# MoE expert phase: bank assignment of the scattered output and the order of hidden-turn, gather and evacuation steps on Act, DVE and PE

A Trainium2 kernel in raw Bass, reviewed for correctness before it was run.

## The reference

~~~python
import jax, jax.numpy as jnp
from jax import lax
import numpy as np
D_MODEL = 1024
BATCH = 1
SEQ = 256
DEPTH = 2
GRID_W = 64
CTX_LEN = 256
N_MIXERS = 3
HEAD_DIM = 64
N_HEADS = D_MODEL // HEAD_DIM
MLA_Q_LORA = 3 * D_MODEL // 8
MLA_KV_LORA = D_MODEL // 4
MLA_QK_NOPE = 64
MLA_QK_ROPE = 32
MLA_V_DIM = 64
SWA_KV_HEADS = N_HEADS // 4
SWA_WINDOW = 128
GA_KV_HEADS = N_HEADS // 2
Q_BLOCK = 128
D_FF = ((8 * D_MODEL // 3 + 127) // 128) * 128
N_EXPERTS = 8
TOP_K = 2
EXPERT_FF = D_FF // 2
ROPE_THETA = 10000.0
NORM_EPS = 1e-6
NEG_INF = -1e30
kernel_name = "hybrid_mla_swa_axialgqa_moe_dit"
def _rmsnorm(x, g):
    xf = x.astype(jnp.float32)
    y = xf * lax.rsqrt(jnp.mean(xf * xf, axis=-1, keepdims=True) + NORM_EPS)
    return (y * g.astype(jnp.float32)).astype(x.dtype)
def _modulate(h, shift, scale):
    return h * (1 + scale) + shift
def _axial_rope_tables(rows_n, rot_dim):
    n_freq = rot_dim // 4
    inv = ROPE_THETA ** (-jnp.arange(n_freq, dtype=jnp.float32) / n_freq)
    rows = jnp.broadcast_to(jnp.arange(rows_n, dtype=jnp.float32)[:, None], (rows_n, GRID_W)).reshape(-1)
    cols = jnp.broadcast_to(jnp.arange(GRID_W, dtype=jnp.float32)[None, :], (rows_n, GRID_W)).reshape(-1)
    ang = jnp.concatenate([rows[:, None] * inv, cols[:, None] * inv], axis=-1)
    return jnp.cos(ang), jnp.sin(ang)
def _rope(x, cos, sin):
    half = x.shape[-1] // 2
    xf = x.astype(jnp.float32)
    x1, x2 = xf[..., :half], xf[..., half:]
    cs = cos[None, :, None, :]
    sn = sin[None, :, None, :]
    return jnp.concatenate([x1 * cs - x2 * sn, x2 * cs + x1 * sn], axis=-1).astype(x.dtype)
def _softmax_attend(q, ks, vs, masks, sink):
    scores = []
    for k, m in zip(ks, masks):
        s = jnp.einsum('bqhgd,bkhd->bhgqk', q, k).astype(jnp.float32)
        if m is not None:
            s = jnp.where(m, s, NEG_INF)
        scores.append(s)
    lens = [s.shape[-1] for s in scores]
    if sink is not None:
        sk = sink.astype(jnp.float32)[None, :, :, None, None]
        scores.append(jnp.broadcast_to(sk, scores[0].shape[:-1] + (1,)))
    p = jax.nn.softmax(jnp.concatenate(scores, axis=-1), axis=-1)
    out = 0
    off = 0
    for v, n in zip(vs, lens):
        out = out + jnp.einsum('bhgqk,bkhd->bqhgd', p[..., off:off + n].astype(v.dtype), v)
        off += n
    return out
def _dense_blocks(q, k_l, v_l, k_c, v_c):
    b, s, hkv, g, dk = q.shape
    nb = s // Q_BLOCK
    qb = jnp.moveaxis(q.reshape(b, nb, Q_BLOCK, hkv, g, dk), 1, 0)
    ob = lax.map(lambda qi: _softmax_attend(qi, (k_l, k_c), (v_l, v_c), (None, None), None), qb)
    return jnp.moveaxis(ob, 0, 1).reshape(b, s, hkv, g, -1)
def _window_blocks(q, k_l, v_l, k_c, v_c, sink):
    b, s, hkv, g, dk = q.shape
    nb = s // Q_BLOCK
    def bands(t):
        tp = jnp.pad(t, ((0, 0), (Q_BLOCK, Q_BLOCK), (0, 0), (0, 0))).reshape(b, nb + 2, Q_BLOCK, hkv, -1)
        band = jnp.concatenate([tp[:, :-2], tp[:, 1:-1], tp[:, 2:]], axis=2)
        return jnp.moveaxis(band, 1, 0)
    qpos = jnp.arange(s).reshape(nb, Q_BLOCK)
    kpos = jnp.arange(nb)[:, None] * Q_BLOCK - Q_BLOCK + jnp.arange(3 * Q_BLOCK)[None, :]
    inside = (kpos >= 0) & (kpos < s)
    valid = (jnp.abs(qpos[:, :, None] - kpos[:, None, :]) <= SWA_WINDOW) & inside[:, None, :]
    qb = jnp.moveaxis(q.reshape(b, nb, Q_BLOCK, hkv, g, dk), 1, 0)
    ob = lax.map(lambda a: _softmax_attend(a[0], (a[1], k_c), (a[2], v_c), (a[3], None), sink),
                 (qb, bands(k_l), bands(v_l), valid))
    return jnp.moveaxis(ob, 0, 1).reshape(b, s, hkv, g, -1)
def _mla(h_l, h_c, w_dq, q_norm_g, w_uq, w_dkv, kv_norm_g, w_ukv, w_o, cos, sin, need_ctx):
    def project(h, rotate):
        b, l, _ = h.shape
        q = (_rmsnorm(h @ w_dq, q_norm_g) @ w_uq).reshape(b, l, N_HEADS, MLA_QK_NOPE + MLA_QK_ROPE)
        q_nope, q_rope = q[..., :MLA_QK_NOPE], q[..., MLA_QK_NOPE:]
        kv_a = h @ w_dkv
        c_kv = _rmsnorm(kv_a[..., :MLA_KV_LORA], kv_norm_g)
        k_rope = kv_a[..., MLA_KV_LORA:][:, :, None, :]
        if rotate:
            q_rope = _rope(q_rope, cos, sin)
            k_rope = _rope(k_rope, cos, sin)
        kv = (c_kv @ w_ukv).reshape(b, l, N_HEADS, MLA_QK_NOPE + MLA_V_DIM)
        k = jnp.concatenate([kv[..., :MLA_QK_NOPE],
                             jnp.broadcast_to(k_rope, (b, l, N_HEADS, MLA_QK_ROPE))], axis=-1)
        v = kv[..., MLA_QK_NOPE:]
        q = jnp.concatenate([q_nope, q_rope], axis=-1) * (MLA_QK_NOPE + MLA_QK_ROPE) ** -0.5
        return q[:, :, :, None, :], k, v
    b, s, _ = h_l.shape
    q_l, k_l, v_l = project(h_l, True)
    q_c, k_c, v_c = project(h_c, False)
    y_l = _dense_blocks(q_l, k_l, v_l, k_c, v_c).reshape(b, s, -1) @ w_o
    y_c = None
    if need_ctx:
        o_c = _softmax_attend(q_c, (k_c,), (v_c,), (None,), None)
        y_c = o_c.reshape(b, h_c.shape[1], -1) @ w_o
    return y_l, y_c
def _gqa_project(h, w_qkv, n_kv, q_norm_g, k_norm_g, cos, sin, rotate):
    b, l, _ = h.shape
    nq = N_HEADS * HEAD_DIM
    nk = n_kv * HEAD_DIM
    qkv = h @ w_qkv
    q = qkv[..., :nq].reshape(b, l, N_HEADS, HEAD_DIM)
    k = qkv[..., nq:nq + nk].reshape(b, l, n_kv, HEAD_DIM)
    v = qkv[..., nq + nk:].reshape(b, l, n_kv, HEAD_DIM)
    if q_norm_g is not None:
        q = _rmsnorm(q, q_norm_g)
        k = _rmsnorm(k, k_norm_g)
    if rotate:
        q = _rope(q, cos, sin)
        k = _rope(k, cos, sin)
    q = (q * HEAD_DIM ** -0.5).reshape(b, l, n_kv, N_HEADS // n_kv, HEAD_DIM)
    return q, k, v
def _swa(h_l, h_c, w_qkv, sinks, w_o, cos, sin, need_ctx):
    b, s, _ = h_l.shape
    sink = sinks.reshape(SWA_KV_HEADS, N_HEADS // SWA_KV_HEADS)
    q_l, k_l, v_l = _gqa_project(h_l, w_qkv, SWA_KV_HEADS, None, None, cos, sin, True)
    q_c, k_c, v_c = _gqa_project(h_c, w_qkv, SWA_KV_HEADS, None, None, cos, sin, False)
    y_l = _window_blocks(q_l, k_l, v_l, k_c, v_c, sink).reshape(b, s, -1) @ w_o
    y_c = None
    if need_ctx:
        o_c = _softmax_attend(q_c, (k_c,), (v_c,), (None,), sink)
        y_c = o_c.reshape(b, h_c.shape[1], -1) @ w_o
    return y_l, y_c
def _axial_gqa(h_l, h_c, w_qkv, q_norm_g, k_norm_g, w_o, cos, sin, need_ctx):
    b, s, _ = h_l.shape
    q_l, k_l, v_l = _gqa_project(h_l, w_qkv, GA_KV_HEADS, q_norm_g, k_norm_g, cos, sin, True)
    q_c, k_c, v_c = _gqa_project(h_c, w_qkv, GA_KV_HEADS, q_norm_g, k_norm_g, cos, sin, False)
    y_l = _dense_blocks(q_l, k_l, v_l, k_c, v_c).reshape(b, s, -1) @ w_o
    y_c = None
    if need_ctx:
        o_c = _softmax_attend(q_c, (k_c,), (v_c,), (None,), None)
        y_c = o_c.reshape(b, h_c.shape[1], -1) @ w_o
    return y_l, y_c
def _swiglu(t, w_gate_up, w_down):
    gu = t @ w_gate_up
    f = w_down.shape[0]
    return (jax.nn.silu(gu[..., :f]) * gu[..., f:]) @ w_down
def _moe(t, router_w, router_b, w_gate_up, w_down):
    logits = (t @ router_w).astype(jnp.float32) + router_b.astype(jnp.float32)
    top_v, top_i = lax.top_k(logits, TOP_K)
    gates = jax.nn.softmax(top_v, axis=-1)
    combine = jnp.sum(jax.nn.one_hot(top_i, N_EXPERTS, dtype=jnp.float32) * gates[..., None], axis=-2)
    y = jnp.zeros_like(t)
    for e in range(N_EXPERTS):
        y = y + combine[:, e:e + 1].astype(t.dtype) * _swiglu(t, w_gate_up[e], w_down[e])
    return y
def setup_inputs(seed: int = 0) -> dict:
    key = jax.random.key(seed)
    ks = iter(jax.random.split(key, 40))
    n_a = len(range(0, DEPTH, N_MIXERS))
    n_b = len(range(1, DEPTH, N_MIXERS))
    n_c = len(range(2, DEPTH, N_MIXERS))
    n_dense = len(range(0, DEPTH, 2))
    n_moe = len(range(1, DEPTH, 2))
    d = D_MODEL
    attn = N_HEADS * HEAD_DIM
    def rn(shape, std=1.0):
        return jax.random.normal(next(ks), shape, jnp.float32) * std
    def w(shape, fan_in, gain=1.0):
        return rn(shape, gain * fan_in ** -0.5)
    def g(shape):
        return 1.0 + rn(shape, 0.05)
    return {
        "x": rn((BATCH, SEQ, d)),
        "c": rn((BATCH, d)),
        "ctx": rn((BATCH, CTX_LEN, d)),
        "c_ctx": rn((d,)),
        "ada_w": w((DEPTH, d, 6 * d), d, 0.5),
        "ada_b": rn((DEPTH, 6 * d), 0.02),
        "norm_g": g((DEPTH, 2, d)),
        "final_norm_g": g((d,)),
        "mla_w_dq": w((n_a, d, MLA_Q_LORA), d),
        "mla_q_norm_g": g((n_a, MLA_Q_LORA)),
        "mla_w_uq": w((n_a, MLA_Q_LORA, N_HEADS * (MLA_QK_NOPE + MLA_QK_ROPE)), MLA_Q_LORA),
        "mla_w_dkv": w((n_a, d, MLA_KV_LORA + MLA_QK_ROPE), d),
        "mla_kv_norm_g": g((n_a, MLA_KV_LORA)),
        "mla_w_ukv": w((n_a, MLA_KV_LORA, N_HEADS * (MLA_QK_NOPE + MLA_V_DIM)), MLA_KV_LORA),
        "mla_w_o": w((n_a, N_HEADS * MLA_V_DIM, d), N_HEADS * MLA_V_DIM),
        "swa_w_qkv": w((n_b, d, (N_HEADS + 2 * SWA_KV_HEADS) * HEAD_DIM), d),
        "swa_sinks": rn((n_b, N_HEADS), 0.5),
        "swa_w_o": w((n_b, attn, d), attn),
        "ga_w_qkv": w((n_c, d, (N_HEADS + 2 * GA_KV_HEADS) * HEAD_DIM), d),
        "ga_q_norm_g": g((n_c, HEAD_DIM)),
        "ga_k_norm_g": g((n_c, HEAD_DIM)),
        "ga_w_o": w((n_c, attn, d), attn),
        "ffn_w_gate_up": w((n_dense, d, 2 * D_FF), d),
        "ffn_w_down": w((n_dense, D_FF, d), D_FF),
        "moe_router_w": w((n_moe, d, N_EXPERTS), d),
        "moe_router_b": rn((n_moe, N_EXPERTS), 0.01),
        "moe_w_gate_up": w((n_moe, N_EXPERTS, d, 2 * EXPERT_FF), d),
        "moe_w_down": w((n_moe, N_EXPERTS, EXPERT_FF, d), EXPERT_FF),
    }
def reference(x, c, ctx, c_ctx, ada_w, ada_b, norm_g, final_norm_g,
              mla_w_dq, mla_q_norm_g, mla_w_uq, mla_w_dkv, mla_kv_norm_g, mla_w_ukv, mla_w_o,
              swa_w_qkv, swa_sinks, swa_w_o,
              ga_w_qkv, ga_q_norm_g, ga_k_norm_g, ga_w_o,
              ffn_w_gate_up, ffn_w_down,
              moe_router_w, moe_router_b, moe_w_gate_up, moe_w_down):
    b, s, d = x.shape
    n_lat = b * s
    rows_n = s // GRID_W
    cos_mla, sin_mla = _axial_rope_tables(rows_n, MLA_QK_ROPE)
    cos_h, sin_h = _axial_rope_tables(rows_n, HEAD_DIM)
    sc = jax.nn.silu(c)
    scc = jax.nn.silu(c_ctx)
    for i in range(DEPTH):
        need_ctx = i < DEPTH - 1
        mod_l = (sc @ ada_w[i] + ada_b[i]).reshape(b, 6, 1, d)
        mod_c = (scc @ ada_w[i] + ada_b[i]).reshape(6, d)
        h_l = _modulate(_rmsnorm(x, norm_g[i, 0]), mod_l[:, 0], mod_l[:, 1])
        h_c = _modulate(_rmsnorm(ctx, norm_g[i, 0]), mod_c[0], mod_c[1])
        kind, j = i % N_MIXERS, i // N_MIXERS
        if kind == 0:
            y_l, y_c = _mla(h_l, h_c, mla_w_dq[j], mla_q_norm_g[j], mla_w_uq[j], mla_w_dkv[j],
                            mla_kv_norm_g[j], mla_w_ukv[j], mla_w_o[j], cos_mla, sin_mla, need_ctx)
        elif kind == 1:
            y_l, y_c = _swa(h_l, h_c, swa_w_qkv[j], swa_sinks[j], swa_w_o[j], cos_h, sin_h, need_ctx)
        else:
            y_l, y_c = _axial_gqa(h_l, h_c, ga_w_qkv[j], ga_q_norm_g[j], ga_k_norm_g[j], ga_w_o[j],
                                  cos_h, sin_h, need_ctx)
        x = x + mod_l[:, 2] * y_l
        if need_ctx:
            ctx = ctx + mod_c[2] * y_c
        h_l = _modulate(_rmsnorm(x, norm_g[i, 1]), mod_l[:, 3], mod_l[:, 4])
        tokens = h_l.reshape(n_lat, d)
        if need_ctx:
            h_c = _modulate(_rmsnorm(ctx, norm_g[i, 1]), mod_c[3], mod_c[4])
            tokens = jnp.concatenate([tokens, h_c.reshape(-1, d)], axis=0)
        f = i // 2
        if i % 2 == 0:
            out = _swiglu(tokens, ffn_w_gate_up[f], ffn_w_down[f])
        else:
            out = _moe(tokens, moe_router_w[f], moe_router_b[f], moe_w_gate_up[f], moe_w_down[f])
        x = x + mod_l[:, 5] * out[:n_lat].reshape(b, s, d)
        if need_ctx:
            ctx = ctx + mod_c[5] * out[n_lat:].reshape(ctx.shape)
    return _rmsnorm(x, final_norm_g)
_drawn_inputs = setup_inputs
def setup_inputs(seed=0):
    import zlib
    import numpy as np
    out = dict(_drawn_inputs(seed))
    spreads = {}
    factors = {'mla_q_norm_g': 8.0, 'mla_kv_norm_g': 7.35, 'swa_sinks': 64.0, 'moe_router_b': 23.072}
    for name, (base, spread) in spreads.items():
        noise = np.random.default_rng([zlib.crc32(name.encode()), seed]).standard_normal(out[name].shape)
        drawn = base * np.exp(spread * noise) if base else spread * noise
        out[name] = __import__('jax').numpy.asarray(drawn.astype(out[name].dtype))
    for name, factor in factors.items():
        out[name] = (out[name] * factor).astype(out[name].dtype)
    return out
~~~

## The kernel before

This version passed the check below.

Parts that the change does not touch are left out, as marked.

~~~python
import numpy as np
import concourse.bass as bass
from concourse import mybir
from contextlib import ExitStack
D = 1024
T = 512
TL = 256
GRID_W = 64
H = 16
HD = 64
QL, KVL, NOPE, ROPE = 384, 256, 64, 32
QKD = NOPE + ROPE
DFF = 2816
NEXP, EFF = 8, 1408
EPS = 1e-6
NEG = -1e30
P = 128
KC = D // P
NMOD = 6 * KC
SLOTS = 3
ONE = 1
SLOT = 2304
ADA_W = 256
ADA_FIRST = 8
ADA_TILES = 6 * D // ADA_W
GROUPS = ((0, 6, (3, 3, 2)), (6, 5, (2, 2, 2, 2)))
# ... lines 27 to 37 left out
ITEMS = ffn_items()
NITEMS = len(ITEMS)
# ... lines 40 to 42 left out
DONE_BY_ITEM = [0]
for _kind, _g, _k, _f, _m in ITEMS:
    DONE_BY_ITEM.append(DONE_BY_ITEM[-1] + (1 if _kind == "up" else _k))
PER_EXP = DONE_BY_ITEM[-1]
HALF_EXP = DONE_BY_ITEM[NITEMS // 2]
# ... lines 48 to 54 left out
ADA_MLA = ADA_TILES - ADA_FIRST
assert ADA_MLA == H and BASE_FFN0 % SLOTS == 0 and BASE_KV1 % SLOTS == 0 and BASE_FFN1 % SLOTS == 0
Q_SLOT = 2
ROWS_A = {"norm_g": (0, 32), "final_g": (32, 8), "q_norm_g": (40, 3), "kv_norm_g": (43, 2),
          "c": (45, 8), "c_ctx": (53, 8), "ada_b0": (61, NMOD)}
NROWS_A = 61 + NMOD
def build(nc, x, c, ctx_x, c_ctx, ada_w, ada_b, norm_g, final_g, w_dq, q_norm_g, w_uq, w_dkv, kv_norm_g,
# ... lines 62 to 64 left out
    ALU, ACT, AX = mybir.AluOpType, mybir.ActivationFunctionType, mybir.AxisListType
    stack = ExitStack()
    with stack:
# ... lines 68 to 75 left out
        def sem(name):
            return stack.enter_context(nc.semaphore(name))
# ... lines 78 to 231 left out
        B = [stack.enter_context(nc.psum_tensor(f"bank{i}", [P, 512], f32)) for i in range(8)]
        ADA_BANK = B[7]
# ... lines 234 to 275 left out
        wo = [{s: sem(f"wo{i}_{s}") for s in ("done", "added")} for i in range(2)]
        ff = {s: sem(f"ffn_{s}") for s in ("pe", "silu", "hid", "hid_hi", "hid_lo", "added")}
        s_kv1 = sem("kv1_done")
        s_kf = sem("k1_f32")
# ... lines 280 to 296 left out
        mo = {s: sem(f"moe_{s}") for s in ("rank", "tok_turned", "tok", "fits", "pick", "put_tok", "put_turned",
                                           "put_hi", "put_lo", "gathered", "xg", "pe", "silu", "hid", "hid_turned",
                                           "hid_hi",
                                           "hid_lo", "y_hi", "y_lo", "scattered", "weighted", "added")}
        s_sel = sem("selected")
        s_oT = sem("out_turned")
# ... lines 303 to 306 left out
        from_one += [ad["lo"], ad["lo"], ad["mm"]]
        from_one += [mo[k] for k in ("pe", "hid", "hid_lo", "y_lo")]
        from_one += [ff[k] for k in ("pe", "hid", "hid_lo", "added")]
        K_BANKS = (5, 2)
        LAT, CTX = slice(0, TL), slice(TL, T)
        HALVES = (LAT, CTX)
        def norms_of(layer, which):
            return gain[layer][:, which], (lambda kc, v: mod[layer][:, 24 * which + kc, v:v + 1])
        def used(n):
            if n < BASE_PROJ0:
                return ada_first_mm, n + 1
            if n < BASE_WO0:
                return s_pj, (2, 3, 6)[n - BASE_PROJ0]
            if n < BASE_FFN0:
                return wo[0]["done"], sum(WO_COLS_0[:n - BASE_WO0 + 1]) // P
            if n < BASE_KV1:
                e, s = divmod(n - BASE_FFN0, NITEMS)
                return ff["pe"], ONE + e * PER_EXP + DONE_BY_ITEM[s + 1]
            if n < BASE_WO1:
                return s_kv1, 2 * (n - BASE_KV1 + 1)
            return wo[1]["done"], sum(WO_COLS_1[:n - BASE_WO1 + 1]) // P
        AUX = (0, 1, 2, 0)
        AUX_WIDE = (3, 4, 3, 4)
        OUT_WIDE = (0, 1, 2, 5)
        GATHERS = ((tok_hi, xg_hi, 0), (tok_hi, xg_hi, 4), (tok_lo, xg_lo, 0), (tok_lo, xg_lo, 4))
        def y_runs(m, k):
            cut = min(max(4 - m, 0), k)
            return [r for r in ((3, m * P, 0, cut), (4, max(m - 4, 0) * P, cut, k - cut)) if r[3]]
        block = stack.enter_context(nc.Block())
        @block.sync
        def _(sp):
            def load(dst, src, s):
                sp.dma_start(dst, src).then_inc(s, 16)
            def row_chunks(a):
                return a.rearrange("(r p) -> r p", p=P)
            load(ident[:, :], k_ident, s_id)
            for name, src in (("norm_g", norm_g.rearrange("a b (r p) -> (a b r) p", p=P)),
                              ("final_g", row_chunks(final_g)), ("q_norm_g", row_chunks(q_norm_g[0])),
# ... lines 345 to 426 left out
        def _(pool):
# ... lines 428 to 442 left out
            def hidden(q, e_gu, f, k, nt):
# ... lines 444 to 448 left out
                pool.tensor_tensor(hid_lo[:, f, 0:nt], hid[:, b, 0:nt], hid_hi[:, f, 0:nt].bitcast(f32),
                                   ALU.subtract).then_inc(q["hid_lo"], 1)
            def ffn(q, e, nt):
                for gr, (f0, nf, parts) in enumerate(GROUPS):
# ... lines 453 to 476 left out
            def moe_hidden(e, n):
                for k in range(11):
# ... lines 479 to 482 left out
                    pool.tensor_tensor(sh_lo[:, k, 0:n], s_hid[:, k % 2, 0:n], sh_hi[:, k, 0:n].bitcast(f32),
                                       ALU.subtract).then_inc(mo["hid_lo"], 1)
            pool.wait_ge(mo["fits"], 2)
            with pool.Fori(0, NEXP) as e:
# ... lines 487 to 489 left out
        def _(act):
# ... lines 491 to 548 left out
            for kc in range(1, KC, 2):
                act.wait_ge(s_xT, kc + 1)
                act.copy(x_t[:, kc, :], B[2 + kc % 4][:, :]).then_inc(s_xc1, 1)
            def x_ready(kc):
                act.wait_ge(s_xc1 if kc % 2 else s_xc, kc // 2 + 1)
# ... lines 554 to 674 left out
            def x_after_wo(layer):
                return lambda kc: act.wait_ge(wo[layer]["added"], KC if layer else kc + 1)
            def ffn_split(q, e, s, base):
                slot = s % SLOTS
                act.wait_ge(raw_full[slot], e * (32 * NITEMS // SLOTS) + 32 * (base // SLOTS + s // SLOTS + 1))
                act.wait_ge(q["pe"], ONE + e * PER_EXP + DONE_BY_ITEM[s - 2])
                act.copy(w_hi[:, slot, 0:item_size(ITEMS[s % NITEMS])],
                         raw[:, slot, 0:item_size(ITEMS[s % NITEMS])]).then_inc(split_hi, 1)
            def ffn_body(q, e, base, nt, last, tail, with_ada):
                for s, item in enumerate(ITEMS):
# ... lines 685 to 713 left out
            def x_after_ffn(layer, n_exp):
                return lambda kc: act.wait_ge(ff["added"], ONE + 16 * n_exp)
            norm("n11", KC, D, T, lambda kc: x_t[:, kc, :], x_after_ffn(0, 2), B[6], norms_of(1, 0)[1], h_hi, 2)
            for c2 in range(2):
# ... lines 718 to 776 left out
            for s in range(2):
                split(BASE_FFN1 + s, item_size(ITEMS[s]))
            norm("n12", KC, D, TL, lambda kc: x_t[:, kc, LAT], x_after_wo(1), B[6], norms_of(1, 1)[1], h_hi, 1)
            for k in range(8):
                if k == 3:
                    act.wait_ge(s_rt, 3)
                    act.activation(gate[:, :, 1:2], gate[:, :, 0:1], ACT.Exp).then_inc(s_gx, 1)
                act.wait_ge(mo["tok_turned"], k + 1)
                act.copy((tok_hi, tok_lo)[k // 4][:, (k // 2) % 2, (k % 2) * 512:(k % 2 + 1) * 512],
                         B[2 + k % 6][:, :]).then_inc(mo["tok"], 1)
            act.wait_ge(*normed("n12", "lo", KC))
            def xg_copies(done, banks):
                for j, (_, dst, kc) in enumerate(GATHERS):
                    act.wait_ge(mo["gathered"], done + (j + 1))
                    act.copy(dst[:, kc:kc + 4, :], B[banks[j]][:, :].rearrange("p (k n) -> p k n", k=4))\
                       .then_inc(mo["xg"], 1)
            def turned_hi(e, k):
                act.wait_ge(mo["hid_turned"], e * 11 + (k + 1))
                act.copy(sh_hi[:, k, 0:P], B[5][:, 0:P]).then_inc(mo["hid_hi"], 1)
            def moe_body(e, first, last, is_wide):
                n = TL if is_wide else P
                for s, item in enumerate(ITEMS):
                    if s + 2 < NITEMS or not last:
                        s2, slot = s + 2, (s + 2) % SLOTS
                        act.wait_ge(raw_full[slot],
                                    e * (32 * NITEMS // SLOTS) + 32 * (BASE_FFN1 // SLOTS + s2 // SLOTS + 1))
                        act.wait_ge(mo["pe"], ONE + e * NITEMS + s)
                        act.copy(w_hi[:, slot, 0:item_size(ITEMS[s2 % NITEMS])],
                                 raw[:, slot, 0:item_size(ITEMS[s2 % NITEMS])]).then_inc(split_hi, 1)
                    if item[0] == "up":
                        k = item[3]
                        act.wait_ge(mo["pe"], ONE + e * NITEMS + (s + 1))
                        act.wait_ge(mo["hid"], ONE + e * 11 + max(k - 1, 0))
                        act.activation(s_sil[:, k % 2, 0:n], B[6 + k % 2][:, 0:n], ACT.Silu).then_inc(mo["silu"], 1)
                        if not is_wide and item[2]:
                            turned_hi(e, k - 1)
                    if not is_wide and s == 6:
                        turned_hi(e, 5)
                    if s == 14 and not last:
                        xg_copies(e * 4 + 4, AUX_WIDE if is_wide else AUX)
                    if not is_wide and s == 14:
                        turned_hi(e, 10)
                    if s in (15, 17) and not is_wide:
                        h = (s - 15) // 2
                        if h == 0 and not first:
                            act.wait_ge(mo["added"], e * 4)
                        act.wait_ge(mo["pe"], ONE + e * NITEMS + (s + 1))
                        act.copy(y_hi[:, h * 512:(h + 1) * 512], B[3 + h][:, :]).then_inc(mo["y_hi"], 1)
                if is_wide:
                    act.sem_inc(mo["y_hi"], 2)
            def expert(e, first, last):
                with act.If(act.value_load(wide[0:1, bass.ds(e, 1)], min_val=0, max_val=1) > 0):
                    moe_body(e, first, last, True)
                with act.Else():
                    moe_body(e, first, last, False)
            act.wait_ge(mo["fits"], 2)
            xg_copies(0, AUX)
            for b in range(4):
                act.wait_ge(mo["put_turned"], b + 1)
                act.copy(put_hi[:, 2 * b:2 * b + 2, CTX],
                         B[(3, 4, 6, 7)[b]][:, :].rearrange("p (e t) -> p e t", e=2)).then_inc(mo["put_hi"], 1)
            with act.If(act.value_load(any_wide[0:1, 0:1], min_val=0, max_val=1) > 0):
# ... lines 839 to 845 left out
            expert(NEXP - 1, False, True)
            act.wait_ge(mo["added"], 4 * NEXP)
            norm("nf", KC, D, TL, lambda kc: x_t[:, kc, LAT], lambda kc: None, B[6], None, None, 1)
        @block.vector
        def _(dve):
# ... lines 851 to 854 left out
            def norm(key, chunks, nt, src, gains, shift, dst_hi, dst_lo, parts):
# ... lines 856 to 869 left out
                for kc in range(chunks):
                    for v in range(parts):
                        cs = HALVES[v] if parts == 2 else slice(0, nt)
                        dve.scalar_tensor_tensor(out=sq[:, kc, cs], in0=src(kc, cs), scalar=gains(kc, v),
                                                 in1=rstd[:, cs], op0=ALU.mult, op1=ALU.mult).then_inc(norm_sem["tmp"], 1)
                    if kc and dst_hi is not None:
                        low(kc - 1)
                if dst_hi is not None:
# ... lines 878 to 903 left out
            for kc in range(0, KC, 2):
                dve.wait_ge(s_xT, kc + 1)
                dve.tensor_copy(x_t[:, kc, :], B[2 + kc % 4][:, :]).then_inc(s_xc, 1)
            for n in range(2, ADA_FIRST):
                lo_of(n % SLOTS, KC * ADA_W, n + 1)
# ... lines 909 to 930 left out
            dve.tensor_tensor(kr_rot[rr, :], B[5][rr, 0:TL], cs_mla[rr, 1, 0, :], ALU.mult).then_inc(s_kr, 1)
            dve.tensor_tensor(kr[rr, LAT], kr[rr, LAT], cs_mla[rr, 0, 0, :], ALU.mult).then_inc(s_kr, 1)
            dve.wait_ge(s_kr, 2)
            dve.tensor_tensor(kr[rr, LAT], kr[rr, LAT], kr_rot[rr, :], ALU.add).then_inc(s_kr, 1)
            dve.wait_ge(s_krhi, 2)
            for j in range(2):
# ... lines 937 to 980 left out
            def mla_rope(n):
# ... lines 982 to 986 left out
                dve.wait_ge(m["rope"], n * 3 + 2)
                dve.tensor_tensor(mq[rr, :, LAT], mq[rr, :, LAT], mq_rot[rr, :, :], ALU.add).then_inc(m["rope"], 1)
            def mla_q_lo(n):
                dve.wait_ge(m["q_hi"], n + 1)
# ... lines 991 to 1040 left out
            dve.wait_ge(s_mod, 12)
            def add_out(layer, mc, bank, parts, which, done):
                for v in range(parts):
                    last = dve.scalar_tensor_tensor(out=x_t[:, mc, HALVES[v]], in0=bank[:, HALVES[v]],
# ... lines 1045 to 1047 left out
            def wo_phase(layer, base, cols, parts):
# ... lines 1049 to 1052 left out
                for k, w in enumerate(cols):
                    if k + 2 < len(cols):
                        lo_of((base + k + 2) % SLOTS, sizes[k + 2], base + k + 3)
                    for j in range(w // P):
                        dve.wait_ge(wo[layer]["done"], mc + 1)
                        add_out(layer, mc, B[mc % 2], parts, 2, wo[layer]["added"])
                        mc += 1
            def ffn_body(q, layer, e, base, nt, parts, last, tail):
                for s, item in enumerate(ITEMS):
# ... lines 1062 to 1071 left out
                    if item[0] == "up":
                        k = item[3]
                        dve.wait_ge(q["silu"], e * 11 + (k + 1))
                        if k >= 2:
                            dve.wait_ge(q["hid_lo"], ONE + e * 11 + (k - 1))
                        else:
                            dve.wait_ge(q["hid_lo"], ONE + e * 11)
                        hb = hid[:, k % 2, 0:nt]
                        formed = dve.tensor_tensor(hb, B[2 * (k % 2) + 1][:, 0:nt], sil[:, k % 2, 0:nt], ALU.mult)
                        formed.then_inc(q["hid"], 1)
                    else:
                        _, gr, n_out, _, m0 = item
                        for j in range(n_out):
                            dve.wait_ge(q["pe"], ONE + e * PER_EXP + (DONE_BY_ITEM[s] + j + 1))
                            dve.wait_ge(q["added"], ONE + e * 16 + (m0 + j + 1 if gr else 0))
                            add_out(layer, m0 + j, B[4 + (m0 + j) % 3], parts, 5, q["added"])
            def ffn(q, layer, n_exp, base, nt, parts, tail):
# ... lines 1089 to 1092 left out
            for s in range(2):
                lo_of((BASE_FFN0 + s) % SLOTS, item_size(ITEMS[s]), BASE_FFN0 + s + 1)
            dve.wait_ge(wo[0]["added"], KC)
            norm("n02", KC, T, lambda kc, cs: x_t[:, kc, cs], lambda kc, v: ga[0][1][:, kc, v:v + 1],
                 norms_of(0, 1)[1], h_hi, h_lo, 2)
# ... lines 1098 to 1102 left out
            dve.wait_ge(s_mod, 20)
            dve.wait_ge(ff["added"], ONE + 32)
            norm("n11", KC, T, lambda kc, cs: x_t[:, kc, cs], lambda kc, v: ga[1][0][:, kc, v:v + 1],
                 norms_of(1, 0)[1], h_hi, h_lo, 2)
            dve.wait_ge(s_krot1, 1)
            dve.tensor_tensor(kf_rot[:, :, :], B[4][:, :].rearrange("p (c t) -> p c t", c=2), cs_gqa[:, 1],
                              ALU.mult).then_inc(s_krope1, 1)
            dve.tensor_tensor(kf[:, :, LAT], kf[:, :, LAT], cs_gqa[:, 0], ALU.mult).then_inc(s_krope1, 1)
            dve.wait_ge(s_krope1, 2)
            dve.tensor_tensor(kf[:, :, LAT], kf[:, :, LAT], kf_rot[:, :, :], ALU.add).then_inc(s_krope1, 1)
            for b in range(2):
                dve.wait_ge(s_v1hi, b + 1)
# ... lines 1115 to 1170 left out
            for s in range(2):
                lo_of((BASE_FFN1 + s) % SLOTS, item_size(ITEMS[s]), BASE_FFN1 + s + 1)
            dve.wait_ge(wo[1]["added"], KC)
            norm("n12", KC, TL, lambda kc, cs: x_t[:, kc, cs], lambda kc, v: ga[1][1][:, kc, 0:1],
                 norms_of(1, 1)[1], h_hi, h_lo, 1)
# ... lines 1176 to 1213 left out
            for t in range(2):
                dve.tensor_scalar(comb[:, t, :], iota[:, 0:NEXP], top_f[:, t, 0:1], gate[:, t, 3:4], ALU.is_equal,
                                  ALU.mult).then_inc(s_rs, 1)
                dve.tensor_scalar(hot[:, t, :], iota[:, 0:NEXP], top_f[:, t, 1:2], gate[:, t, 2:3], ALU.is_equal,
                                  ALU.mult).then_inc(s_rs, 1)
            dve.wait_ge(s_rs, 12)
            dve.tensor_tensor(comb[:, :, :], comb[:, :, :], hot[:, :, :], ALU.add).then_inc(s_rs, 1)
            dve.wait_ge(s_rs, 13)
            def turned_lo(e, k):
                dve.wait_ge(mo["hid_hi"], e * 11 + (k + 1))
                dve.tensor_tensor(sh_lo[:, k, 0:P], B[5][:, 0:P],
                                  sh_hi[:, k, 0:P].bitcast(f32), ALU.subtract).then_inc(mo["hid_lo"], 1)
            def moe_body(e, first, last, is_wide):
                n = TL if is_wide else P
                for s, item in enumerate(ITEMS):
                    if s + 2 < NITEMS or not last:
                        s2 = s + 2
                        lo_of(s2 % SLOTS, item_size(ITEMS[s2 % NITEMS]), e * NITEMS + (BASE_FFN1 + s2 + 1))
                    if item[0] == "up":
                        k = item[3]
                        dve.wait_ge(mo["silu"], e * 11 + (k + 1))
                        if is_wide:
                            dve.wait_ge(mo["hid_lo"], ONE + e * 11 + max(k - 1, 0))
                        elif k >= 2:
                            dve.wait_ge(mo["hid_turned"], e * 11 + (k - 1))
                        elif not first:
                            dve.wait_ge(mo["hid_lo"], ONE + e * 11)
                        dve.tensor_tensor(s_hid[:, k % 2, 0:n], B[6 + k % 2][:, n:2 * n], s_sil[:, k % 2, 0:n],
                                          ALU.mult).then_inc(mo["hid"], 1)
                    if s == 1 and not first:
                        put_back(e - 1)
                    if not is_wide:
                        if item[0] == "up" and item[2]:
                            turned_lo(e, item[3] - 1)
                        elif s == 6:
                            turned_lo(e, 5)
                        elif s == 14:
                            turned_lo(e, 10)
                    if s in (15, 17) and not is_wide:
                        h = (s - 15) // 2
                        dve.wait_ge(mo["y_hi"], e * 2 + (h + 1))
                        dve.tensor_tensor(y_lo[:, h * 512:(h + 1) * 512], B[3 + h][:, :],
                                          y_hi[:, h * 512:(h + 1) * 512].bitcast(f32), ALU.subtract)\
                           .then_inc(mo["y_lo"], 1)
                if is_wide:
                    dve.sem_inc(mo["y_lo"], 2)
            def put_back(e):
                def gate5(mc):
                    return mod[1][:, 8 * 5 + mc, 0:1]
                with dve.If(dve.value_load(wide[0:1, bass.ds(e, 1)], min_val=0, max_val=1) > 0):
                    dve.wait_ge(mo["pe"], e * NITEMS + (ONE + NITEMS))
                    for j in range(4):
                        for i in range(2):
                            cs = slice(i * TL, (i + 1) * TL)
                            last = dve.scalar_tensor_tensor(out=y_tmp[:, j, cs], in0=B[OUT_WIDE[j]][:, cs],
                                                            scalar=gate5(2 * j + i), in1=cb[:, e, :],
                                                            op0=ALU.mult, op1=ALU.mult)
                        last.then_inc(mo["weighted"], 1)
                    for j in range(4):
                        dve.wait_ge(mo["weighted"], e * 4 + (j + 1))
                        dve.tensor_tensor(x_t[:, 2 * j:2 * j + 2, LAT], x_t[:, 2 * j:2 * j + 2, LAT],
                                          y_tmp[:, j, :].rearrange("p (i t) -> p i t", i=2), ALU.add)\
                           .then_inc(mo["added"], 1)
                with dve.Else():
                    for j in range(4):
                        dve.wait_ge(mo["scattered"], e * 4 + (j + 1))
                        for i in range(2):
                            mc = 2 * j + i
                            dve.scalar_tensor_tensor(out=x_t[:, mc, LAT], in0=B[AUX[j]][:, i * TL:(i + 1) * TL],
                                                     scalar=gate5(mc), in1=x_t[:, mc, LAT], op0=ALU.mult,
                                                     op1=ALU.add).then_inc(mo["added" if i else "weighted"], 1)
            def expert(e, first, last):
                with dve.If(dve.value_load(wide[0:1, bass.ds(e, 1)], min_val=0, max_val=1) > 0):
                    moe_body(e, first, last, True)
                with dve.Else():
                    moe_body(e, first, last, False)
            for e in range(NEXP):
                for t in range(2):
                    dve.tensor_scalar(pick[:, e, TL + t * P:TL + (t + 1) * P], iota[:, :],
                                      slot_no[:, t, e:e + 1], None, ALU.is_equal).then_inc(mo["pick"], 1)
            for e in range(NEXP):
                for t in range(2):
                    dve.tensor_scalar(put_tok[:, e, t * P:(t + 1) * P], iota[:, :], slot_no[:, t, e:e + 1],
                                      comb[:, t, e:e + 1], ALU.is_equal, ALU.mult).then_inc(mo["put_tok"], 1)
# ... lines 1298 to 1313 left out
            put_back(NEXP - 1)
            dve.wait_ge(mo["added"], 4 * NEXP)
            fg = ROWS_A["final_g"][0]
            norm("nf", KC, TL, lambda kc, cs: x_t[:, kc, cs], lambda kc, v: cols_a[:, fg + kc:fg + kc + 1],
                 None, None, None, 1)
            for t in range(2):
# ... lines 1320 to 1323 left out
        def _(pe):
            def mm(out_, lhs, rhs, start, stop):
                return pe.matmul(out_, lhs, rhs, start=start, stop=stop, skip_group_check=True)
            def three(out_, wh, wl, xh, xl, first, last):
                mm(out_, wh, xh, first, False)
                mm(out_, wh, xl, False, False)
                return mm(out_, wl, xh, False, last)
            def slot_view(t, slot, nk, cols):
                return t[:, slot, 0:nk * cols].rearrange("p (k n) -> p k n", k=nk)
# ... lines 1333 to 1400 left out
            pe.wait_ge(s_const, 16 * 9)
            mm(B[5][0:QKD, 0:TL], rot_mla[rr, :], kr[rr, LAT], True, True).then_inc(s_krr, 1)
            pe.wait_ge(*normed("nq", "rms", 1))
            norm_sum("nc", 2, T, B[6])
# ... lines 1405 to 1523 left out
            def out_proj(layer, base, cols, yh, yl, nt):
                mc = 0
                for k, w in enumerate(cols):
# ... lines 1527 to 1530 left out
                    for j in range(w // P):
                        if mc >= 2:
                            pe.wait_ge(wo[layer]["added"], mc - 1)
                        for kc in range(KC):
                            last = three(B[mc % 2][:, 0:nt], wh[:, kc, j * P:(j + 1) * P],
# ... lines 1536 to 1539 left out
            def ffn(q, e, base, nt, with_ada):
                for s, (kind, gr, k, f0, m0) in enumerate(ITEMS):
# ... lines 1542 to 1545 left out
                    n_ada = e * (ADA_TILES // 2) + (ADA_MLA + s)
                    pe.wait_ge(split_hi, e * NITEMS + (base + s + 1))
                    pe.wait_ge(split_lo, e * NITEMS + (base + s + 1))
                    if kind == "up":
                        pe.wait_ge(q["hid"], ONE + e * 11 + max(f0 - 1, 0))
                        wh, wl = slot_view(w_hi, slot, KC, 256), slot_view(w_lo, slot, KC, 256)
                        for half in range(2):
# ... lines 1553 to 1559 left out
                    else:
                        nf = GROUPS[gr][1]
                        wh, wl = slot_view(w_hi, slot, nf, k * P), slot_view(w_lo, slot, nf, k * P)
                        for j in range(k):
                            pe.wait_ge(q["added"], ONE + e * 16 + (8 * gr + max(m0 + j - 2, 0)))
                            if j == 0:
                                pe.wait_ge(q["hid_lo"], ONE + e * 11 + (f0 + nf - 1))
                            for kc in range(nf - 1):
                                three(B[4 + (m0 + j) % 3][:, 0:nt], wh[:, kc, j * P:(j + 1) * P],
                                      wl[:, kc, j * P:(j + 1) * P], hid_hi[:, kc, 0:nt], hid_lo[:, kc, 0:nt],
                                      kc == 0, False)
                        if with_half:
                            ada_half(n_ada, 0)
                        pe.wait_ge(q["hid_lo"], ONE + e * 11 + (f0 + nf))
                        for j in range(k):
                            three(B[4 + (m0 + j) % 3][:, 0:nt], wh[:, nf - 1, j * P:(j + 1) * P],
                                  wl[:, nf - 1, j * P:(j + 1) * P], hid_hi[:, nf - 1, 0:nt],
                                  hid_lo[:, nf - 1, 0:nt], False, True).then_inc(q["pe"], 1)
                    if with_half:
                        ada_half(n_ada, 1)
# ... lines 1580 to 1695 left out
                    for kc in range(4):
                        for t in range(2):
                            last = mm(B[banks[j]][:, kc * P:(kc + 1) * P],
                                      src[:, t, (c0 + kc) * P:(c0 + kc + 1) * P],
                                      pick[:, e, TL + t * P:TL + (t + 1) * P] if isinstance(e, int) else
                                      pick[:, bass.ds(e, 1), TL + t * P:TL + (t + 1) * P], t == 0, t == 1)
                    last.then_inc(mo["gathered"], 1)
            def scatter(e):
                with pe.If(pe.value_load(wide[0:1, bass.ds(e, 1)], min_val=0, max_val=1) > 0):
                    pe.wait_ge(mo["added"], e * 4 + 4)
                    pe.sem_inc(mo["scattered"], 4)
                with pe.Else():
                    pe.wait_ge(mo["y_lo"], ONE + e * 2 + 2)
                    pe.wait_ge(mo["y_hi"], e * 2 + 2)
                    for j in range(4):
                        if j == 3:
                            pe.wait_ge(mo["added"], e * 4 + 1)
                        for i in range(2):
                            mc = 2 * j + i
                            cs = slice(mc * P, (mc + 1) * P)
                            out_ = B[AUX[j]][:, i * TL:(i + 1) * TL]
                            mm(out_, y_hi[:, cs], put_hi[:, e, CTX], True, False)
                            mm(out_, y_lo[:, cs], put_hi[:, e, CTX], False, False)
                            last = mm(out_, y_hi[:, cs], put_lo[:, e, CTX], False, True)
                        last.then_inc(mo["scattered"], 1)
            def turn_hidden(e, k):
                pe.wait_ge(mo["hid"], ONE + e * 11 + (k + 1))
                pe.wait_ge(mo["hid_lo"], ONE + e * 11 + k)
                pe.transpose(B[5][:, 0:P], s_hid[:, k % 2, 0:P], ident[:, :])\
                    .then_inc(mo["hid_turned"], 1)
            def narrow_down(e, gr, k, f0, m0, wh, wl):
                nf = GROUPS[gr][1]
                for kc in range(nf):
                    if m0 == 0 and kc == 2:
                        turn_hidden(e, f0 + nf - 1)
                    if kc == nf - 1:
                        pe.wait_ge(mo["hid_lo"], ONE + e * 11 + (f0 + nf))
                    elif kc == 0:
                        pe.wait_ge(mo["hid_lo"], ONE + e * 11 + (f0 + nf - 1))
                    for bank, c0, j, n in y_runs(m0, k):
                        out_, cs = B[bank][:, c0:c0 + n * P], slice(j * P, (j + n) * P)
                        mm(out_, sh_hi[:, f0 + kc, 0:P], wh[:, kc, cs], gr == 0 and kc == 0 and c0 == 0, False)
                        mm(out_, sh_hi[:, f0 + kc, 0:P], wl[:, kc, cs], False, False)
                        done = mm(out_, sh_lo[:, f0 + kc, 0:P], wh[:, kc, cs], False, gr == 1 and kc == nf - 1)
                return done
            def wide_down(e, gr, k, f0, m0, wh, wl):
                nf = GROUPS[gr][1]
                pe.wait_ge(mo["hid_lo"], ONE + e * 11 + (f0 + nf))
                for j in range(k):
                    mc = m0 + j
                    for kc in range(nf):
                        done = three(B[OUT_WIDE[mc // 2]][:, (mc % 2) * TL:(mc % 2 + 1) * TL],
                                     wh[:, kc, j * P:(j + 1) * P], wl[:, kc, j * P:(j + 1) * P],
                                     sh_hi[:, f0 + kc, :], sh_lo[:, f0 + kc, :], gr == 0 and kc == 0 and mc % 2 == 0,
                                     gr == 1 and kc == nf - 1)
                return done
            def moe_body(e, first, last, is_wide):
                pe.wait_ge(mo["xg"], e * 4 + 4)
                for s, (kind, gr, k, f0, m0) in enumerate(ITEMS):
                    slot = s % SLOTS
                    pe.wait_ge(split_hi, e * NITEMS + (BASE_FFN1 + s + 1))
                    pe.wait_ge(split_lo, e * NITEMS + (BASE_FFN1 + s + 1))
                    if kind == "up":
                        pe.wait_ge(mo["hid"], ONE + e * 11 + max(f0 - 1, 0))
                        wh, wl = slot_view(w_hi, slot, KC, 256), slot_view(w_lo, slot, KC, 256)
                        bank = B[6 + f0 % 2]
                        for half in range(2 if is_wide else 0):
                            cs = slice(half * P, (half + 1) * P)
                            for kc in range(KC):
                                done = three(bank[:, half * TL:(half + 1) * TL], wh[:, kc, cs], wl[:, kc, cs],
                                             h_hi[:, kc, LAT], h_lo[:, kc, LAT], kc == 0, kc == KC - 1)
                        for kc in range(0 if is_wide else KC):
                            mm(bank[:, 0:256], xg_hi[:, kc, :], wh[:, kc, :], kc == 0, False)
                            mm(bank[:, 0:256], xg_hi[:, kc, :], wl[:, kc, :], False, False)
                            done = mm(bank[:, 0:256], xg_lo[:, kc, :], wh[:, kc, :], False, kc == KC - 1)
                    else:
                        nf = GROUPS[gr][1]
                        wh, wl = slot_view(w_hi, slot, nf, k * P), slot_view(w_lo, slot, nf, k * P)
                        if gr == 0 and m0 == 0:
                            if not is_wide:
                                pe.wait_ge(mo["y_lo"], ONE + e * 2)
                            elif not first:
                                pe.wait_ge(mo["added"], e * 4)
                        done = (wide_down if is_wide else narrow_down)(e, gr, k, f0, m0, wh, wl)
                    done.then_inc(mo["pe"], 1)
                    if s == 1 and not first:
                        scatter(e - 1)
                    if not is_wide and kind == "up" and k:
                        turn_hidden(e, f0 - 1)
                    if s == 13 and not last:
                        if is_wide:
                            pe.wait_ge(mo["y_lo"], ONE + e * 2)
                            gather(e + 1, AUX_WIDE)
                        else:
                            if not first:
                                pe.wait_ge(mo["added"], e * 4)
                            gather(e + 1, AUX)
                if is_wide:
                    pe.sem_inc(mo["hid_turned"], 11)
            def expert(e, first, last):
                with pe.If(pe.value_load(wide[0:1, bass.ds(e, 1)], min_val=0, max_val=1) > 0):
                    moe_body(e, first, last, True)
                with pe.Else():
                    moe_body(e, first, last, False)
            pe.wait_ge(mo["fits"], 2)
            pe.wait_ge(mo["tok"], 8)
            pe.wait_ge(mo["pick"], 2 * NEXP)
            gather(0, AUX)
            for b in range(4):
                pe.wait_ge(mo["put_tok"], 4 * (b + 1))
# ... lines 1806 to 1833 left out
_NAMES = ("x", "c", "ctx", "c_ctx", "ada_w", "ada_b", "norm_g", "final_norm_g", "mla_w_dq", "mla_q_norm_g",
          "mla_w_uq", "mla_w_dkv", "mla_kv_norm_g", "mla_w_ukv", "mla_w_o", "swa_w_qkv", "swa_sinks", "swa_w_o",
          "ffn_w_gate_up", "ffn_w_down", "moe_router_w", "moe_router_b", "moe_w_gate_up", "moe_w_down")
def constants():
    def angles(rot_dim):
# ... lines 1839 to 1841 left out
        cols = np.tile(np.arange(GRID_W, dtype=np.float32), TL // GRID_W)
        return np.concatenate([rows[:, None] * inv, cols[:, None] * inv], axis=-1).astype(np.float32)
    def table(rot_dim, first, copies):
        a = angles(rot_dim).T
        out = np.zeros((P, 2, 2, TL), np.float32)
# ... lines 1847 to 1851 left out
        return out
    def rotation(width, rot_dim, first, copies):
        r = np.zeros((P, width), np.float32)
        half = rot_dim // 2
# ... lines 1856 to 1873 left out
def kernel(**inputs):
# ... lines 1875 to 1879 left out
    args = [nc.dram_tensor(n, a.shape, mybir.dt.from_np(a.dtype), kind="ExternalInput").ap()
            for n, a in arrays.items()]
    args.append(nc.dram_tensor("out", (1, TL, D), mybir.dt.float32, kind="ExternalOutput").ap())
# ... lines 1883 to 1886 left out
~~~

## The change

The change tightens the per-expert pipeline of the MoE layer. The fourth scattered output block moves from a second use of bank 0 to bank 3, so the scatter no longer stops for the first put-back. The activation and vector engines serve the turned hidden chunk, and the activation engine the gathered tokens, before they split the next weight item, and they evacuate the first half of the expert output one item later. The narrow down projection waits for each hidden chunk as it needs it, instead of for nearly the whole group at its start.

~~~diff
--- before.py
+++ after.py
@@ -325,8 +325,9 @@
             if n < BASE_WO1:
                 return s_kv1, 2 * (n - BASE_KV1 + 1)
             return wo[1]["done"], sum(WO_COLS_1[:n - BASE_WO1 + 1]) // P
         AUX = (0, 1, 2, 0)
+        OUT = (0, 1, 2, 3)
         AUX_WIDE = (3, 4, 3, 4)
         OUT_WIDE = (0, 1, 2, 5)
         GATHERS = ((tok_hi, xg_hi, 0), (tok_hi, xg_hi, 4), (tok_lo, xg_lo, 0), (tok_lo, xg_lo, 4))
         def y_runs(m, k):
@@ -795,8 +796,12 @@
                 act.copy(sh_hi[:, k, 0:P], B[5][:, 0:P]).then_inc(mo["hid_hi"], 1)
             def moe_body(e, first, last, is_wide):
                 n = TL if is_wide else P
                 for s, item in enumerate(ITEMS):
+                    if s == 14 and not last:
+                        xg_copies(e * 4 + 4, AUX_WIDE if is_wide else AUX)
+                    if s in (6, 14) and not is_wide:
+                        turned_hi(e, 5 if s == 6 else 10)
                     if s + 2 < NITEMS or not last:
                         s2, slot = s + 2, (s + 2) % SLOTS
                         act.wait_ge(raw_full[slot],
                                     e * (32 * NITEMS // SLOTS) + 32 * (BASE_FFN1 // SLOTS + s2 // SLOTS + 1))
@@ -809,19 +814,13 @@
                         act.wait_ge(mo["hid"], ONE + e * 11 + max(k - 1, 0))
                         act.activation(s_sil[:, k % 2, 0:n], B[6 + k % 2][:, 0:n], ACT.Silu).then_inc(mo["silu"], 1)
                         if not is_wide and item[2]:
                             turned_hi(e, k - 1)
-                    if not is_wide and s == 6:
-                        turned_hi(e, 5)
-                    if s == 14 and not last:
-                        xg_copies(e * 4 + 4, AUX_WIDE if is_wide else AUX)
-                    if not is_wide and s == 14:
-                        turned_hi(e, 10)
-                    if s in (15, 17) and not is_wide:
-                        h = (s - 15) // 2
+                    if s in (16, 17) and not is_wide:
+                        h = s - 16
                         if h == 0 and not first:
                             act.wait_ge(mo["added"], e * 4)
-                        act.wait_ge(mo["pe"], ONE + e * NITEMS + (s + 1))
+                        act.wait_ge(mo["pe"], ONE + e * NITEMS + (16 + 2 * h))
                         act.copy(y_hi[:, h * 512:(h + 1) * 512], B[3 + h][:, :]).then_inc(mo["y_hi"], 1)
                 if is_wide:
                     act.sem_inc(mo["y_hi"], 2)
             def expert(e, first, last):
@@ -1225,8 +1224,10 @@
                                   sh_hi[:, k, 0:P].bitcast(f32), ALU.subtract).then_inc(mo["hid_lo"], 1)
             def moe_body(e, first, last, is_wide):
                 n = TL if is_wide else P
                 for s, item in enumerate(ITEMS):
+                    if s in (6, 14) and not is_wide:
+                        turned_lo(e, 5 if s == 6 else 10)
                     if s + 2 < NITEMS or not last:
                         s2 = s + 2
                         lo_of(s2 % SLOTS, item_size(ITEMS[s2 % NITEMS]), e * NITEMS + (BASE_FFN1 + s2 + 1))
                     if item[0] == "up":
@@ -1244,14 +1245,10 @@
                         put_back(e - 1)
                     if not is_wide:
                         if item[0] == "up" and item[2]:
                             turned_lo(e, item[3] - 1)
-                        elif s == 6:
-                            turned_lo(e, 5)
-                        elif s == 14:
-                            turned_lo(e, 10)
-                    if s in (15, 17) and not is_wide:
-                        h = (s - 15) // 2
+                    if s in (16, 17) and not is_wide:
+                        h = s - 16
                         dve.wait_ge(mo["y_hi"], e * 2 + (h + 1))
                         dve.tensor_tensor(y_lo[:, h * 512:(h + 1) * 512], B[3 + h][:, :],
                                           y_hi[:, h * 512:(h + 1) * 512].bitcast(f32), ALU.subtract)\
                            .then_inc(mo["y_lo"], 1)
@@ -1278,9 +1275,9 @@
                     for j in range(4):
                         dve.wait_ge(mo["scattered"], e * 4 + (j + 1))
                         for i in range(2):
                             mc = 2 * j + i
-                            dve.scalar_tensor_tensor(out=x_t[:, mc, LAT], in0=B[AUX[j]][:, i * TL:(i + 1) * TL],
+                            dve.scalar_tensor_tensor(out=x_t[:, mc, LAT], in0=B[OUT[j]][:, i * TL:(i + 1) * TL],
                                                      scalar=gate5(mc), in1=x_t[:, mc, LAT], op0=ALU.mult,
                                                      op1=ALU.add).then_inc(mo["added" if i else "weighted"], 1)
             def expert(e, first, last):
                 with dve.If(dve.value_load(wide[0:1, bass.ds(e, 1)], min_val=0, max_val=1) > 0):
@@ -1707,14 +1704,12 @@
                 with pe.Else():
                     pe.wait_ge(mo["y_lo"], ONE + e * 2 + 2)
                     pe.wait_ge(mo["y_hi"], e * 2 + 2)
                     for j in range(4):
-                        if j == 3:
-                            pe.wait_ge(mo["added"], e * 4 + 1)
                         for i in range(2):
                             mc = 2 * j + i
                             cs = slice(mc * P, (mc + 1) * P)
-                            out_ = B[AUX[j]][:, i * TL:(i + 1) * TL]
+                            out_ = B[OUT[j]][:, i * TL:(i + 1) * TL]
                             mm(out_, y_hi[:, cs], put_hi[:, e, CTX], True, False)
                             mm(out_, y_lo[:, cs], put_hi[:, e, CTX], False, False)
                             last = mm(out_, y_hi[:, cs], put_lo[:, e, CTX], False, True)
                         last.then_inc(mo["scattered"], 1)
@@ -1727,12 +1722,9 @@
                 nf = GROUPS[gr][1]
                 for kc in range(nf):
                     if m0 == 0 and kc == 2:
                         turn_hidden(e, f0 + nf - 1)
-                    if kc == nf - 1:
-                        pe.wait_ge(mo["hid_lo"], ONE + e * 11 + (f0 + nf))
-                    elif kc == 0:
-                        pe.wait_ge(mo["hid_lo"], ONE + e * 11 + (f0 + nf - 1))
+                    pe.wait_ge(mo["hid_lo"], ONE + e * 11 + (f0 + kc + 1))
                     for bank, c0, j, n in y_runs(m0, k):
                         out_, cs = B[bank][:, c0:c0 + n * P], slice(j * P, (j + n) * P)
                         mm(out_, sh_hi[:, f0 + kc, 0:P], wh[:, kc, cs], gr == 0 and kc == 0 and c0 == 0, False)
                         mm(out_, sh_hi[:, f0 + kc, 0:P], wl[:, kc, cs], False, False)
@@ -1771,11 +1763,10 @@
                     else:
                         nf = GROUPS[gr][1]
                         wh, wl = slot_view(w_hi, slot, nf, k * P), slot_view(w_lo, slot, nf, k * P)
                         if gr == 0 and m0 == 0:
-                            if not is_wide:
-                                pe.wait_ge(mo["y_lo"], ONE + e * 2)
-                            elif not first:
+                            pe.wait_ge(mo["y_lo"], ONE + e * 2)
+                            if not first:
                                 pe.wait_ge(mo["added"], e * 4)
                         done = (wide_down if is_wide else narrow_down)(e, gr, k, f0, m0, wh, wl)
                     done.then_inc(mo["pe"], 1)
                     if s == 1 and not first:
~~~

## The check

The check is the build for the chip, then a run in the instruction-level simulator with its race detector on. The run must end, and the outputs must be finite and agree with the reference within bounds. The ways it can end:

A. it passes
B. a data race: two accesses to the same memory (SBUF, PSUM or DRAM) that nothing orders, a PSUM bank conflict among them
C. a semaphore race: a wait that different increments can meet, or an increment or clear that is not ordered with a wait and can change what the wait sees
D. deadlock or hang: instructions wait on each other for ever, whether the build finds the cycle, the simulator stops, or the run times out
E. NaN or inf turns up in an output or on the way
F. wrong values: finite, but they differ from the reference by more than the check allows
G. a read of memory that was never written or still holds another tile's data, or an access out of bounds
H. the build refuses the kernel: no space, an operand or instruction that the hardware rules do not allow, or a check of the builder such as low-precision accumulation
I. the chip stops the program with an error

## The review, before the run

`GROUPS` gives 18 items: ups at 0–5 and 9–13, group-0 downs at 6–8 (m 0, 3, 6) and group-1 downs at 14–17 (m 0, 2, 4, 6). Several helper bodies are left out. The change does not touch them.

**Bank 3, which deserves the least trust.** `OUT = (0, 1, 2, 3)` gives bank 3 a new writer, `scatter(e-1)` at item 1 of expert e, and a new reader, `put_back(e-1)`.
- Before the write: in the narrow branch, bank 3 held y of expert e-1. `scatter` waits for `y_lo` and `y_hi` at their full counts for that expert, so both evacuations are over.
- After the read: the next writer in a narrow expert is item 6. It now runs `pe.wait_ge(mo["added"], e * 4)` when not first, so all four put-backs are done.
- In a wide expert the next writer is `gather(e + 1, AUX_WIDE)` at item 13. It follows the same wait at item 6 in PE order.
- A wide e-1 takes the other `scatter` branch and never writes bank 3 there.
- Writer and reader both index `OUT[j]`. Gathers and `xg_copies` both keep `AUX`.
- The dropped `added >= e*4+1` wait only protected the second use of bank 0.
- Banks 0–2 hold the gather for e, which is evacuated under `pe.wait_ge(mo["xg"], e * 4 + 4)`.

**New waits at the first down item.** `y_lo >= ONE + 2e` is already met in a wide expert, because each earlier expert adds two. `added >= 4e` needs `put_back(e-1)`, which DVE runs at item 1. When expert e-1 is narrow, that in turn needs the scatter PE issues at its own item 1. There is no cycle.

**Per-chunk hidden waits.** Chunk f is ready at `ONE + 11e + f + 1`, and `narrow_down` waits for exactly `f0 + kc + 1`. In group 0, kc 0 and 1 wait for counts 1 and 2. At kc 2, `turn_hidden(5)` needs `hid` 6 and `hid_lo` 5, both produced at item 5. kc 5 then waits for 6.
- In group 1, kc 0 and 1 wait for 7 and 8. `turn_hidden(10)` needs `hid_lo` 10, and kc 4 waits for 11.
- `sh_hi` is covered through `hid_hi`, which DVE waits on before `hid_lo`.
- Bank 5 is rewritten only after the previous `hid_lo`.

**Reordered Act and DVE work.** At item 6, Act's `turned_hi(5)` needs PE inside item 6. Item 6's weights were split at item 4, and item 7's at item 5. The delayed split is item 8's, which PE does not need yet.
- At item 14, PE order is `turn_hidden(9)`, gather, item 14 with `turn_hidden(10)`. Act order is `turned_hi(9)`, `xg_copies`, `turned_hi(10)`, split 16. These match.
- Items 14 and 15 were split at 12 and 13, so PE never waits for a split that is stuck behind its own turn.
- DVE's `turned_lo` needs only Act's copy, which now precedes Act's split too.
- `xg` is overwritten only after `gathered`, which PE raises after its last up of e.

**Evacuating y.** At item 16, h = 0 waits for `ONE + 18e + 16`, so items 0–15 are done and bank 3 (m 0–3) is complete. At item 17, h = 1 waits for 18, so bank 4 is complete. These are the old thresholds. While Act and DVE read bank 3, PE's items 16 and 17 work only in bank 4, since `y_runs` for m = 4 and 6 touches nothing else. Each expert still adds two to `y_hi` and to `y_lo`, and `y_hi` is rewritten only after `added >= 4e`.

**First and last expert.** With `first`, no `added` wait is issued. With `last`, the gather and its copies are skipped together. The final `scatter` and `put_back` agree on bank 3, and Act and DVE both wait for `4 * NEXP` before the last norm.

**Numerics and build.** Matmul order, start flags and operands are unchanged. In each scattered bank, the second half's start clears only written-bits after the first half is finished. The new wait values are ones PE already computes in `turn_hidden`.

A 91%, B 3%, C 1%, D 3%, E 0.5%, F 0.5%, G 0.5%, H 0.5%, I 0%.

Forecast: A

## The result

The version passed the check.

## Which parts matter

Each of these was run through the same check:

- the change without its part at lines 799 to 823 (from `if s + 2 < NITEMS or not last:`) of the kernel before: passed the check
- the change without its part at lines 1711 to 1716 (from `if j == 3:`) of the kernel before: gave wrong values ("output 0 (1, 256, 1024): relative error 7.671e-02 (under 2e-2 is asked for); farthest at (0, 79, 774): 1.8999048471450806 for -0.03874245658516884")
- the change without its part at lines 1731 to 1777 (from `if kc == nf - 1:`) of the kernel before: passed the check

## Why

**Bank 3: writer and reader must name the same bank.** `scatter` writes `B[OUT[j]]`, `put_back` reads `B[OUT[j]]`, and `OUT` is `(0, 1, 2, 3)`. A run decides this point. With the scatter part left out, the fourth block goes to `B[AUX[3]]`, which is bank 0, while `put_back` reads bank 3. That bank still holds the expert's own output, already evacuated. The accesses stay ordered, so the reported result is wrong values, "relative error 7.671e-02". The farthest point is column 774, which is mc 6 and hence j 3, the block that moved.

**Bank 3: before the scatter.** A narrow expert e-1 leaves its first four output blocks there. The scatter waits for `mo["y_lo"], ONE + e * 2 + 2` and `mo["y_hi"], e * 2 + 2`, with e naming that expert, so both evacuations are over. The dropped `added` wait protected only the second use of bank 0, which no longer exists.

**Bank 3: after the put-back.** `pe.wait_ge(mo["added"], e * 4)` at the first down item stands before the next writer. The run without the last part restores the old gate, which leaves that wait out for narrow experts, and it passes. That run also brings back the old hidden waits; in it the gate is not the only order.

The code shows a second chain. DVE runs `put_back(e - 1)` in its trip s == 1, after that trip's `hid` increment. PE's fifth up item (f0 = 4) waits for `ONE + e * 11 + 3`, which DVE raises only in trip s == 2, after the put-back in its in-order stream. PE reaches the first down item later still.

**Written-bits.** Bank 3 now carries scatter results before the down projection uses it again. The first down matmul starts with `gr == 0 and kc == 0 and c0 == 0`. By the Trainium skill's "PSUM — Partial Sum Buffer", such a start clears the bits of the whole bank on the written quadrants. The later column blocks then overwrite instead of adding. Without that start, scatter data would leak into y (not run).

**Evacuating y.** Act waits for `ONE + e * NITEMS + (16 + 2 * h)`. For h = 0 this covers items 0 to 15, and `y_runs` puts blocks m 0 to 3 in bank 3, the last of them at item 15. For h = 1 it covers all 18 items. A threshold of 15 would let Act read bank 3 while item 15 writes it (not run).

**Per-chunk waits.** Chunk f0 + kc needs a count of `ONE + e * 11 + (f0 + kc + 1)`. In group 0, `turn_hidden(5)` stands at kc 2 and the wait for six stands at kc 5, later in PE order. One more in that wait would make kc 5 ask for chunk 6. PE turns that chunk only after a later up item, so PE would wait for work further down its own stream (not run). The run with the old waits passes, because they ask for as much or more at kc 0 and all of the group at its last chunk.

**Act order.** The run with the old Act part passes under the new DVE and PE code. Act's new order is therefore not needed for a right result.

**Not settled.** No run removes the DVE reordering by itself. Nothing shows whether the test data sends any expert down the wide branch, so those orders rest on reading. The runs do not separate the narrow gate from the per-chunk waits, and no timing is shown.

## On a chip

Nothing shown says that this version ran on a chip, and no time is given, so any gain from the earlier copies and the dropped wait is open. The Trainium skill's "PSUM — Partial Sum Buffer" says that two engines in one bank and quadrant at once raise an error and can give wrong data, so the orders on bank 3 must hold under real timing and on branches that the data may not have taken.

## The review in hindsight

The forecast was right. The deciding step was to follow bank 3 from the evacuation of y through scatter and put-back to the next down projection, and to check that "Writer and reader both index `OUT[j]`". The run without the scatter part shows that this agreement is needed for right values.

One account was incomplete. The review credits the narrow expert's safety to "It now runs `pe.wait_ge(mo["added"], e * 4)` when not first", and stops there. The run that restores the old gate passes. DVE's program order, with `put_back(e - 1)` in trip s == 1 and the next `hid` increment in trip s == 2, already puts the put-back before PE's first down item. PE's `hid` waits in the up items show this without a run.

The review also says that written-bits are safe in the scatter, but does not close the first down matmul's start on bank 3, which now follows scatter data. The `c0 == 0` start flag settles it. Neither omission alters the forecast.

## What to carry to other kernels

When a change moves a result to another bank, check the writer and the reader as a pair: changing one alone can stay fully ordered and give only wrong values, as the run without the scatter part did. For the new bank, list each engine's last access before and next access after, and check that the next accumulation begins with a start flag that clears the bank's written-bits on the quadrants it writes, and that no other accumulation is still open there. A wait added beside such a move may repeat an order that another chain already gives, so trace each engine's program order before calling it the sole protection.
